# A change to a kernel

A Trainium2 kernel in raw Bass. Each change is traced through the code before it is run; then its result is given, and at the end why.

## The inputs

From the reference program:

~~~python
D_MODEL = 1024
BATCH = 1
SEQ = 512
DEPTH = 1
DEC_BATCH = 8
DEC_SEQ = 1
PAST_LEN = 2048
PAGE_SIZE = 128
H_A = 4
DK_A = 128
DV_A = 128
W_QK_A = H_A * DK_A
W_V_A = H_A * DV_A
C_CONV = 2 * W_QK_A + W_V_A
CONV_W = 4
CHUNK = 64
H_B = 8
HD_B = 64
W_B = H_B * HD_B
MOBA_BLOCK = 256
MOBA_TOPK = 3
Q_BLOCK = 64
ROPE_THETA = 500000.0
ROT_DIM = HD_B // 4
D_FF = 4 * D_MODEL
EPS = 1e-6
SPLIT_SIZES = (C_CONV, W_V_A, H_A, H_A, W_B, W_B, W_B, D_MODEL, D_MODEL)
N_IN = C_CONV + W_V_A + 2 * H_A + 3 * W_B + 2 * D_MODEL
F32 = jnp.float32
kernel_name = 'hybrid_gated_delta_moba_step'
_drawn_inputs = setup_inputs
def setup_inputs(seed: int = 0) -> dict:
    key = jax.random.key(seed)
    keys = jax.random.split(key, 20)
    n_pages = PAST_LEN // PAGE_SIZE
    n_pool = (DEC_BATCH * n_pages * 5) // 4
    def normal(k, shape, scale):
        return jax.random.normal(k, shape, F32) * scale
    def gain(k, shape):
        return 1.0 + normal(k, shape, 0.02)
    perm = jax.random.permutation(keys[4], n_pool)
    page_table = perm[:DEC_BATCH * n_pages].reshape(DEC_BATCH, n_pages).astype(jnp.int32)
    dt = jnp.exp(jax.random.uniform(keys[9], (DEPTH, H_A), F32, math.log(1e-3), math.log(1e-1)))
    return {
        'x_prompt': normal(keys[0], (BATCH, SEQ, D_MODEL), 1.0),
        'x_sample': normal(keys[1], (DEC_BATCH, DEC_SEQ, D_MODEL), 1.0),
        'cache_k': normal(keys[2], (DEPTH, n_pool, PAGE_SIZE, H_B, HD_B), 1.0),
        'cache_v': normal(keys[3], (DEPTH, n_pool, PAGE_SIZE, H_B, HD_B), 1.0),
        'page_table': page_table,
        'state_delta': normal(keys[5], (DEPTH, DEC_BATCH, H_A, DK_A, DV_A), 0.05),
        'state_conv': normal(keys[6], (DEPTH, DEC_BATCH, CONV_W - 1, C_CONV), 1.0),
        'norm1_w': gain(keys[7], (DEPTH, D_MODEL)),
        'w_in': normal(keys[8], (DEPTH, D_MODEL, N_IN), D_MODEL ** -0.5),
        'conv_w': normal(keys[10], (DEPTH, CONV_W, C_CONV), CONV_W ** -0.5),
        'a_log': jnp.log(jax.random.uniform(keys[11], (DEPTH, H_A), F32, 1.0, 16.0)),
        'dt_bias': dt + jnp.log(-jnp.expm1(-dt)),
        'delta_norm_w': gain(keys[12], (DEPTH, DV_A)),
        'w_proj_a': normal(keys[13], (DEPTH, W_V_A, D_MODEL), W_V_A ** -0.5),
        'w_proj_b': normal(keys[14], (DEPTH, W_B, D_MODEL), W_B ** -0.5),
        'w_out': normal(keys[15], (DEPTH, D_MODEL, D_MODEL), D_MODEL ** -0.5),
        'norm2_w': gain(keys[16], (DEPTH, D_MODEL)),
        'w_up': normal(keys[17], (DEPTH, D_MODEL, D_FF), D_MODEL ** -0.5),
        'w_down': normal(keys[18], (DEPTH, D_FF, D_MODEL), D_FF ** -0.5),
        'norm_f_w': gain(keys[19], (D_MODEL,)),
    }
def setup_inputs(seed=0):
    import zlib
    import numpy as np
    out = dict(_drawn_inputs(seed))
    spreads = {}
    factors = {'delta_norm_w': 65.478,
     'norm2_w': 9.353,
     'norm_f_w': 23.397,
     'cache_k': 4.447,
     'cache_v': 4.073}
    for name, (base, spread) in spreads.items():
        noise = np.random.default_rng([zlib.crc32(name.encode()), seed]).standard_normal(out[name].shape)
        drawn = base * np.exp(spread * noise) if base else spread * noise
        out[name] = jnp.asarray(drawn.astype(out[name].dtype))
    for name, factor in factors.items():
        out[name] = (out[name] * factor).astype(out[name].dtype)
    return out
~~~

## The kernel

This version passes the check below. Parts that the changes do not touch are left out, as marked.

~~~python
from contextlib import ExitStack
import numpy as np
import concourse.bass as bass
from concourse import mybir
ALU = mybir.AluOpType
ACT = mybir.ActivationFunctionType
AX = mybir.AxisListType
F32 = mybir.dt.float32
F32R = mybir.dt.float32r
I32 = mybir.dt.int32
U8 = mybir.dt.uint8
P = 128
DM = 1024
SEQ = 512
NS = 8
NT = SEQ + NS
KT = DM // P
# ... lines 18 to 21 left out
CC = 3 * HA * DA
CW = 4
HB, DB = 8, 64
WB = HB * DB
NBLK = 8
TOPK = 3
ROT = DB // 4
HALF = ROT // 2
DFF = 4 * DM
EPS = 1e-6
# ... lines 32 to 38 stand in the diff
Q_SCALE = DA ** -0.5
C_Z, C_BA, C_Q, C_K, C_V, C_GA, C_GB = 1536, 2048, 2056, 2568, 3080, 3592, 4616
# ... lines 41 to 43 left out
N1 = len(UNITS1)
U_GATE = N1
U_MERGE = U_GATE + 16
# ... lines 47 to 70 left out
    return order
GROUPS = NS * NPAGE // 2
# ... lines 73 to 79 stand in the diff
def constants():
    i = np.arange(P)
# ... lines 82 to 103 left out
class Link:
    def __init__(self, eng, sem):
        self.eng, self.sem, self.n = eng, sem, 0
    def __call__(self, ins):
        self.n = self.n + 1
        ins.then_inc(self.sem, 1)
        self.eng.wait_ge(self.sem, self.n)
def hybrid_step(nc, const_f, const_m, x_prompt, x_sample, cache_k, cache_v, page_table, state_delta, state_conv,
# ... lines 112 to 119 left out
    with ExitStack() as ctx:
        pos = [16512]
        def at(name, shape, dt=F32, offset=None):
            size = int(np.prod(shape[1:])) * (1 if dt == U8 else 4)
            if offset is None:
                offset = pos[0]
                pos[0] += (size + 31) // 32 * 32
            return nc.alloc_sbuf_tensor_at(name, shape, dt, offset=offset)
# ... lines 128 to 130 left out
        w_low = at("w_low", [P, 2, KT, P], F32R)
        sq_ = at("sqb", [P, 2, HA, DA], F32, split_at)
        vb1 = at("vb1", [P, WB], F32, split_at + 12800)
        xh = at("xh", [P, KT, NT], F32R)
        xl = at("xl", [P, KT, NT], F32R)
        hw = at("hw", [P, KT, NT], F32, split_at + 16384)
        yy = at("yy", [P, 4, DM], F32, split_at + 16384 + 16640)
        ht_at = pos[0]
        ht = at("ht", [P, KT, NT])
        gate_a = at("gate_a", [P, 8, NT], F32, ht_at)
        prob = at("prob", [P, 2, 512], F32, ht_at)
# ... lines 142 to 148 stand in the diff
        pt = at("pt", [1, P], I32)
        alog = at("alog", [P, HA])
# ... lines 151 to 163 left out
        tail = at("tail", [P, 12, 3 + NS])
# ... lines 165 to 186 left out
        onb_h = at("onb_h", [P, 4, NT], F32R)
        onb_l = at("onb_l", [P, 4, NT], F32R)
# ... lines 189 to 207 left out
        tm = at("tm", [P, NCH, CC], F32, r1 + 28672)
# ... lines 209 to 212 left out
        zs = at("zs", [P, 4, NT], F32, r1 + 53248)
        mts = at("mts", [NS, 3 * WB], F32, r1 + 53248)
        mq = at("mq", [P, 2, NT], F32, r1 + 77952)
# ... lines 216 to 242 left out
        ps = ctx.enter_context(nc.psum_tensor("ps", [P, 8 * 512], F32))
        def bank(b, n=512, rows=P):
            return ps[0:rows, b * 512:b * 512 + n]
        def unit_ps(b):
            return ps[:, b * 1024 + 256:b * 1024 + 256 + NT]
        ident, ones = cf[:, K_ID:K_ID + P], cf[:, K_ONE:K_ONE + P]
# ... lines 249 to 259 left out
        a_own, v_own, g_own = sem("a_own"), sem("v_own"), sem("g_own")
        w_split_hi, w_split_lo, unit_done = sem("w_split_hi"), sem("w_split_lo"), sem("unit_done")
        unit_out = sem("unit_out")
        names = """x_squares eps_set x_roots y_ready y_turned ht_turned ht_out xn_ready xh_out xl_out mq_turned mt_out mts_out vn_out rope_k
            k_prod k_red tap_out conv_out th_out silu_out tm_turned tm_out qk_turned qk_out att_sums att_max att_exp pt_turned
            pt_out att_pv onb_h_out onb_l_out sel_turned pv_done sq_out sq_red gu_ready gb_sums
# ... lines 266 to 270 left out
            hw_out yf_sums yf_root yf_inv ys_out ys_done y_act y_dve v_scaled vb_masked vb_turned vb_out att_norm att_turned""".split()
        S = {n: sem(n) for n in names}
        once = {
# ... lines 274 to 280 stand in the diff
        }
        once_sem = {engine: sem(f"{engine}_steps") for engine in once}
        once_at = {name: (engine, i) for engine, steps in once.items() for i, name in enumerate(steps)}
        once_done = dict.fromkeys(once, 0)
        def did(name):
            engine, i = once_at[name]
            assert once_done[engine] == i, name
            once_done[engine] += 1
            return once_sem[engine], 1
        def done(name):
            engine, i = once_at[name]
            return once_sem[engine], i + 1
# ... lines 293 to 307 left out
        def load_unit(eng, u):
            if u >= 4:
                eng.wait_ge(S_lo, u - 3)
            for half, src in enumerate(w_source(u)):
                eng.dma_start(w_raw[:, u % 4, 4 * half:4 * half + 4, :], src).then_inc(w_landed[u % 4], 16)
        S_hi, S_lo = w_split_hi, w_split_lo
        def split_high(act, u, base=0):
            s = u % 4
            act.wait_ge(w_landed[s], 32 * (u // 4 + 1) + base * 8)
            if not isinstance(base, int) or base + u >= 2:
                act.wait_ge(unit_done, base + (u - 1))
            act.activation(w_high[:, u % 2], w_raw[:, s], ACT.Copy).then_inc(S_hi, 1)
        def split_low(dve, u, base=0):
            dve.wait_ge(S_hi, base + (u + 1))
            dve.tensor_tensor(w_low[:, u % 2], w_raw[:, u % 4], w_high[:, u % 2].bitcast(F32),
                              ALU.subtract).then_inc(S_lo, 1)
        def product(pe, u, out, rhs_h, rhs_l, ks=range(KT), before_k=None, first=0, whole=None):
            n, last = whole or len(ks), None
            for i, k in enumerate(ks):
                if before_k is not None:
                    before_k(i)
                for w, x in ((w_high, rhs_h), (w_high, rhs_l), (w_low, rhs_h)):
                    for a, b in ((0, 256), (256, NT)):
                        last = pe.matmul(out[:, a:b], w[:, u % 2, k, :], x[:, i, a:b],
                                         start=(first + i == 0 and w is w_high and x is rhs_h),
# ... lines 333 to 343 stand in the diff
        def token_half(ap, half):
            return ap[:, 256 * half:256 * half + 256]
# ... lines 346 to 352 stand in the diff
        @block.sync
        def _(sp):
# ... lines 355 to 435 left out
            with sp.Fori(0, 4) as g:
                for i in range(16):
                    sp.wait_ge(S_lo, g * 16 + (U_MLP + i - 3))
# ... lines 439 to 452 left out
            sp.wait_ge(stored_kv, 16 * 4)
            sp.wait_ge(stored_cs, 16 * 2)
# ... lines 455 to 462 stand in the diff
            def by_head(ap):
                return ap.rearrange("p (h d) -> p h d", h=HA)
            def wide(ap):
                return bc(ap.rearrange("p (h o) -> p h o", o=1), [P, HA, DA])
            for stage, c in delta_order():
                if stage == "turn":
                    q, k, vv = (by_head(tm[:, c, i * 512:(i + 1) * 512]) for i in range(3))
                    if c == 0:
                        g.wait_ge(*done("gate_ready"))
                        g.wait_ge(S["tm_out"], 12)
# ... lines 473 to 485 left out
        def _(act):
# ... lines 487 to 490 left out
            act.dma_start(wr[R_CW:R_CW + 48, :], conv_w[0].rearrange("i (t p) -> (i t) p", p=P)).then_inc(wr_landed, 16)
# ... lines 492 to 506 left out
            for half in range(2):
                act.wait_ge(S["y_turned"], 3 + 2 * half)
                for i, k in enumerate(SPLIT_ORDER):
                    act.wait_ge(S["xl_out"], KT * half + max(i, 1))
                    A(token_half(xh[:, k], half), turned_half(k, half), ACT.Copy,
                      scale=fw[:, R_N1 + k:R_N1 + k + 1]).then_inc(S["xh_out"], 1)
            split_high(act, 1)
            def kept_raw(i):
                t, part = divmod(i, 2)
                n = P if t < 4 else NS
                act.wait_ge(S["ht_turned"], i + 1)
                A(ht[:, 4 * part:4 * part + 4, t * P:t * P + n],
                  bank(7).rearrange("p (k c) -> p k c", k=4)[:, :, 0:n], ACT.Copy).then_inc(S["ht_out"], 1)
            def turned_out(m):
                act.wait_ge(S["mq_turned"], m + 1)
                if m == 8:
                    act.wait_ge(*done("masks_out"))
                src = bank(4 + m % 2).rearrange("p (t c) -> p t c", t=4)
                dst = mtqk[:, :, m * P:(m + 1) * P] if m < 8 else mtv[:, :, (m - 8) * P:(m - 7) * P]
# ... lines 526 to 532 stand in the diff
            def head_out(n):
                act.wait_ge(S["qk_turned"], n + 1)
                A((qt if n < 4 else kt)[:, n % 4], bank(7), ACT.Copy, scale=ATT_SCALE if n < 4 else 1.0)\
                    .then_inc(S["qk_out"], 1)
            for u, (kind, j, _) in enumerate(UNITS1[:U_C]):
                split_high(act, u + 2)
                act.wait_ge(unit_done, u + 1)
                if kind in "qkv":
                    m = m_of[u]
                    if m >= 2:
                        act.wait_ge(S["mq_turned"], m - 1)
                    A(mq[:, m % 2], mix_ps(u), ACT.Copy).then_inc(unit_out, 1)
                    if kind == "v":
                        act.wait_ge(unit_out, u + 1)
                        A(vnew_s[:, j], mq[:, m % 2, SEQ:NT], ACT.Copy).then_inc(S["vn_out"], 1)
                        act.wait_ge(S["vn_out"], j + 1)
                else:
# ... lines 550 to 555 stand in the diff
                if u == 4:
                    act.wait_ge(S["ht_out"], 10)
                    act.dma_start(ht_dram, ht[:]).then_inc(ht_kept, 16)
                if u == 7:
                    act.wait_ge(*done("ba_out"))
                    A(beta[:], ba[:, :, 0:HA], ACT.Tanh, scale=0.5).then_inc(*did("sig_out"))
                    link(A(alog[:], alog[:], ACT.Exp))
                    act.wait_ge(*done("sp_in"))
# ... lines 564 to 603 stand in the diff
                if n >= 2:
                    act.wait_ge(S["pt_turned"], n - 1)
                A(prob[:, n % 2, 0:N], score_bank(n, N), ACT.Exp, bias=nbias[:, n % 3:n % 3 + 1],
                  accum_out=rs[:, n:n + 1]).then_inc(S["att_exp"], 1)
            def attention_high(c):
# ... lines 609 to 617 stand in the diff
            act.dma_start(k_sample[0].rearrange("b s h d -> (b s) (h d)"), mts[:, WB:2 * WB])\
                .then_inc(stored_kv, 16)
            act.wait_ge(ht_kept, 16)
            exp_scores(0)
# ... lines 622 to 634 stand in the diff
                    else:
                        z_tanh(m)
                    if 1 <= m <= NC12:
                        conv_turned_out(m - 1)
                    split_high(act, U_C + m + 2)
                elif 2 <= n <= 2 * NC12:
                    conv_tanh((n - 2) // 2)
                if n == 1:
                    act.wait_ge(S["mt_out"], 12)
                    act.wait_ge(S["mts_out"], 12)
                    act.dma_start(v_prompt[0, 0].rearrange("(t p) h d -> p t (h d)", p=P), mtv[:])\
# ... lines 646 to 652 stand in the diff
                u = U_GATE + n
                if n < 4:
                    load_unit(act, u + 4)
                act.wait_ge(unit_done, u + 1)
                if n not in (6, 7):
                    split_high(act, u + 2)
                if n == 0:
                    act.wait_ge(S["pt_turned"], NA)
# ... lines 661 to 666 stand in the diff
            act.wait_ge(*done("tail_turned"))
            act.wait_ge(S["k_prod"], GROUPS)
            A(cst[:], ps[0:3 + NS, 5 * 512:5 * 512 + CC], ACT.Copy).then_inc(*did("tail_out"))
            act.wait_ge(*done("tail_out"))
# ... lines 671 to 673 left out
            A(lg[:], lg[:], ACT.Exp, scale=ATT_SCALE).then_inc(*did("lg_exp"))
            A(own[:], own[:], ACT.Exp, scale=ATT_SCALE).then_inc(*did("own_exp"))
            act.wait_ge(*done("gc_out"))
            A(egc[:], gc[:], ACT.Exp).then_inc(*did("egc_out"))
            for c in range(NCH):
                A(sq4[:, c].rearrange("p a d -> p (a d)"), tm[:, c, 0:2 * HA * DA], ACT.Square).then_inc(S["sq_out"], 1)
# ... lines 680 to 682 left out
            A(qks[:], qks[:], ACT.Sqrt).then_inc(*did("ssr_out"))
# ... lines 684 to 687 left out
            for stage, c in delta_order():
# ... lines 689 to 698 left out
                elif stage == "turn":
                    act.wait_ge(S["q_turned"], c + 1)
                    A(Dm[:, p], by_head(bank(4 + 2 * p)), ACT.Copy).then_inc(S["qt_out"], 1)
                    act.wait_ge(S["ktr_turned"], c + 1)
                    A(Em[:, p], by_head(bank(5 + 2 * p)), ACT.Copy).then_inc(S["kt_out"], 1)
                    act.wait_ge(S["qg_turned"], c + 1)
                    A(qgt[:, p], by_head(bank(p)), ACT.Copy).then_inc(S["qgt_out"], 1)
                elif stage == "start":
                    act.wait_ge(S["e_turned"], c + 1)
                    A(Em[:, p], by_head(bank(4 + 2 * p)), ACT.Copy).then_inc(S["e_out"], 1)
                elif stage.startswith("left"):
                    act.wait_ge(S[f"lv_q{p}"], n_lv)
                    A(sq_[:, p], by_head(bank(p)), ACT.Copy).then_inc(S[f"lv_q_out{p}"], 1)
                elif stage == "inverse_k":
                    act.wait_ge(S["wt_sums"], c + 1)
                    A(Dm[:, p], by_head(bank(p)), ACT.Copy).then_inc(S["wt_out"], 1)
                elif stage == "new_v":
# ... lines 716 to 718 left out
                    A(vnew[:], by_head(bank(4 + 2 * p)), ACT.Copy).then_inc(S["vn_new"], 1)
# ... lines 720 to 725 left out
                elif stage == "keep_out":
# ... lines 727 to 729 left out
                    A(ona_h[:, :, c * P:(c + 1) * P], An[:, p], ACT.Copy).then_inc(S["ona_h_out"], 1)
# ... lines 731 to 807 left out
        def _(v):
            link = Link(v, v_own)
            TT, TS, STT = v.tensor_tensor, v.tensor_scalar, v.scalar_tensor_tensor
            link(v.memset(ba[:], 0.0))
            v.memset(eps[:], EPS).then_inc(S["eps_set"], 1)
            for i, t in enumerate(TILES):
# ... lines 814 to 817 left out
                if i == 1:
                    v.wait_ge(*done("fw_turned"))
                    link(v.tensor_copy(fw[:], ps[:, 1024:1024 + R_N]))
                    TS(fw[:, R_CW:R_NF], fw[:, R_CW:R_NF], 0.5, None, ALU.mult).then_inc(*did("fw_out"))
# ... lines 822 to 829 left out
            TT(xl[:, :, SEQ:NT], xn[:, 0, 0:KT * NS].rearrange("p (k b) -> p k b", k=KT),
               xh[:, :, SEQ:NT].bitcast(F32), ALU.subtract).then_inc(S["xl_out"], 1)
            split_low(v, 0)
            for half in range(2):
                for i, k in enumerate(SPLIT_ORDER):
                    v.wait_ge(S["xh_out"], KT * half + i + 2)
                    STT(token_half(xl[:, k], half), turned_half(k, half), fw[:, R_N1 + k:R_N1 + k + 1],
                        token_half(xh[:, k], half).bitcast(F32), ALU.mult, ALU.subtract).then_inc(S["xl_out"], 1)
            split_low(v, 1)
            v.wait_ge(*done("scr_turned"))
            for i in range(3):
                ins = v.tensor_copy(xp4[:, :, :, i],
                                    bank(5, 12 * 24).rearrange("p (t b i) -> p t b i", t=12, i=3)[:, :, :, i])
                if i == 2:
                    ins.then_inc(*did("scr_out"))
# ... lines 845 to 856 left out
            def rotate(x, cos, sin, tmp):
# ... lines 858 to 864 left out
                return TT(x2, ts[2], ts[3], ALU.add)
            def sample_rotate(first):
                x = mts[:, first:first + WB].rearrange("b (h d) -> b h d", d=DB)
# ... lines 868 to 870 left out
            def prompt_rotate(half):
                x = mtqk[:, :, half * WB:(half + 1) * WB].rearrange("p t (h d) -> p t h d", d=DB)
                tmp = [rtmp[:, i].rearrange("p (t h d) -> p t h d", t=4, d=HALF) for i in range(2)]
                c4 = [bc(rope[:, 0:4, o:o + HALF].rearrange("p t (o d) -> p t o d", o=1), [P, 4, HB, HALF])
                      for o in (0, HALF)]
                return rotate(x, c4[0], c4[1], [tmp[0][:, :, 0:8], tmp[0][:, :, 8:16], tmp[1][:, :, 0:8], tmp[1][:, :, 8:16]])
# ... lines 877 to 883 stand in the diff
                    if back < 3:
                        link(ins)
                    else:
                        ins.then_inc(S["conv_out"], 1)
# ... lines 888 to 897 stand in the diff
                split_low(v, u + 2)
                if u > 0 and UNITS1[u - 1][0] in "qkv":
                    m = (u - 1) - (1 if u - 1 > 4 else 0)
                    v.wait_ge(S["mq_turned"], m + 1)
                    v.tensor_copy(mts[:, m * P:(m + 1) * P], bank(6, P, NS)).then_inc(S["mts_out"], 1)
                if u == 4:
                    v.wait_ge(S["mts_out"], 4)
# ... lines 905 to 909 left out
                if u in (6, 10):
                    v.wait_ge(S["ht_out"], 10)
                    v.wait_ge(S["mt_out"], 4 if u == 6 else 8)
                    prompt_rotate(u // 10).then_inc(S["rope_k"], 1)
                    v.wait_ge(S["rope_k"], 1 + u // 10)
                if u == 11:
                    v.wait_ge(S["mts_out"], 8)
# ... lines 917 to 925 left out
                if u == 8:
                    v.wait_ge(*done("sp_out"))
                    link(TS(gg[:], gg[:], 0.0, None, ALU.max))
                    link(TT(gg[:], gg[:], gt[:], ALU.add))
                    link(TT(gg[:], gg[:], bc(alog[:].rearrange("p (o h) -> p o h", o=1), [P, 5, HA]), ALU.mult))
                    link(TS(gg[:], gg[:], -1.0, None, ALU.mult))
                    v.wait_ge(*done("sig_out"))
                    link(TS(beta[:], beta[:], 0.5, 0.5, ALU.mult, ALU.add))
                    TS(nbeta[:], beta[:], -1.0, None, ALU.mult).then_inc(*did("gate_ready"))
                reduce_keys(n_red, keys_in_unit(u))
# ... lines 936 to 942 stand in the diff
                if q_t:
                    v.wait_ge(S["att_norm"], q_t)
                link(v.reciprocal(rrs[:], rs[:, HB * q_t:HB * (q_t + 1)]))
# ... lines 946 to 952 stand in the diff
                v.wait_ge(S["att_sums"], n + 1)
                link(TT(score_bank(n)[:, N - P:N], score_bank(n)[:, N - P:N], cf[:, K_CAUS:K_CAUS + P], ALU.add))
# ... lines 955 to 958 left out
            v.wait_ge(S["mq_turned"], 12)
            v.tensor_copy(mts[:, 11 * P:12 * P], bank(6, P, NS)).then_inc(S["mts_out"], 1)
            maxima(0)
            maxima(1)
            for n in range(NA):
                q_t, h = divmod(n, HB)
# ... lines 965 to 967 left out
                if n % 2 and m < NC12:
                    conv(m)
                if n % 2 == 0 and n:
                    split_low(v, U_C + m + 2)
                reduce_keys(n_red, keys_in_step(n))
                n_red += keys_in_step(n)
                if n % 2 == 0 and n:
                    if m < NC12:
                        conv_silu(m)
                    else:
# ... lines 978 to 984 stand in the diff
            normalise_rows(3)
            attention_low(3)
            for i in range(GATES_KEYS):
                share = (GROUPS - n_red) // (GATES_KEYS - i)
                split_low(v, U_GATE + i + 2)
                reduce_keys(n_red, share)
                n_red += share
            for half in range(2):
# ... lines 993 to 995 left out
                ins = v.tensor_reduce(s1[:, 8 + 4 * half:12 + 4 * half], src, AX.X, ALU.add)
                if half:
                    ins.then_inc(*did("sel_red"))
# ... lines 999 to 1031 left out
            TT(lg[:].rearrange("p b h g -> p (b h g)"), lg[:].rearrange("p b h g -> p (b h g)"), ps[:, 4 * 512:6 * 512],
               ALU.add).then_inc(*did("lg_biased"))
            v.wait_ge(*done("lg_exp"))
            link(v.tensor_reduce(s1[:], lg[:].rearrange("p b h g -> p (b h) g"), AX.X, ALU.add))
            v.wait_ge(*done("own_exp"))
# ... lines 1037 to 1044 left out
            for c in range(NCH):
                v.wait_ge(S["sq_out"], c + 1)
                v.tensor_reduce(qks[:, c], sq4[:, c], AX.X, ALU.add).then_inc(S["sq_red"], 1)
# ... lines 1048 to 1079 left out
            for stage, c in delta_order():
# ... lines 1081 to 1102 left out
                elif stage == "products":
# ... lines 1104 to 1106 left out
                    for h in range(HA):
                        ins = STT(An[:, p, h], head4(bank(4 + 2 * p))[:, h], nbeta[:, c, h:h + 1], An[:, p, h],
# ... lines 1109 to 1127 left out
                elif stage == "new_state":
# ... lines 1129 to 1131 left out
                    else:
# ... lines 1133 to 1135 left out
                        for h in range(HA):
                            ins = STT(st[:, (c + 1) % 2, h], st[:, c % 2, h], glx[:, c, h:h + 1],
# ... lines 1138 to 1147 left out
                elif stage == "keep_out":
                    v.wait_ge(S["on_turned"], c + 1)
                    for h in range(HA):
                        ins = STT(An[:, p, h], head4(bank(4 + 2 * p))[:, h], fw[:, R_DN:R_DN + 1],
# ... lines 1152 to 1303 left out
            for t, turned, first in ((3, 2, 3072), (1, 5, 0)):
                v.wait_ge(S["yt_turned"], turned)
                TS(yy[:, t], ps[:, first:first + DM], rstd[:, t:t + 1], None, ALU.mult).then_inc(S["y_dve"], 1)
        @block.tensor
        def _(pe):
            mm, tr = pe.matmul, pe.transpose
            def turn4(dst_bank, srcs, n=P):
                for i, s in enumerate(srcs):
                    last = tr(bank(dst_bank)[:, i * P:(i + 1) * P], s, ident)
                return last
            pe.wait_ge(id_landed, 16)
            for i, t in enumerate(TILES):
# ... lines 1316 to 1323 left out
                if t == 4:
                    pe.wait_ge(wr_landed, 16 * 5)
                    tr(ps[:, 1024:1024 + R_N], wr[:], cf[0:R_N, K_ID:K_ID + R_N]).then_inc(*did("fw_turned"))
            def turn_raw(i):
                t, part = divmod(i, 2)
# ... lines 1329 to 1331 left out
                else:
                    pe.wait_ge(unit_out, 1)
# ... lines 1334 to 1337 left out
            def first_unit():
                pe.wait_ge(S["xl_out"], 1 + KT)
                for half, (a, b) in enumerate(((0, 256), (256, NT))):
                    for i, k in enumerate(SPLIT_ORDER):
                        if half:
                            pe.wait_ge(S["xl_out"], 1 + KT + i + 1)
# ... lines 1344 to 1347 left out
                last.then_inc(unit_done, 1)
# ... lines 1349 to 1352 left out
            def turn_moba(m):
                u = m if m < 4 else m + 1
                pe.wait_ge(unit_out, u + 1)
                if m >= 2:
                    pe.wait_ge(S["mt_out"], m - 1)
                if m >= 1:
                    pe.wait_ge(S["mts_out"], m)
                if m == 1:
                    pe.wait_ge(*done("scr_out"))
                turn4(4 + m % 2, [mq[:, m % 2, t * P:(t + 1) * P] for t in range(4)])
                tr(bank(6, P, NS), mq[:, m % 2, SEQ:NT], ident).then_inc(S["mq_turned"], 1)
            def turn_conv(j):
# ... lines 1365 to 1372 stand in the diff
                    pe.wait_ge(*done("ba_out"))
                pe.wait_ge(S["rope_k"], 1 + n // 4)
                if n:
                    pe.wait_ge(S["qk_out"], n)
                turn4(7, [mtqk[:, t, n * P:(n + 1) * P] for t in range(4)]).then_inc(S["qk_turned"], 1)
            for u, (kind, j, _) in enumerate(UNITS1[:U_C]):
                pe.wait_ge(S_lo, u + 1)
                if u >= 2:
                    pe.wait_ge(unit_out, u - 1)
                if u == 0:
                    first_unit()
                elif u <= 5:
                    product(pe, u, unit_ps(u % 2), xh, xl,
# ... lines 1386 to 1392 stand in the diff
                    for t in range(5):
                        n = P if t < 4 else NS
                        last = tr(bank(7)[0:n, 8 * t:8 * t + 8], baf[:, t * P:t * P + n], cf[0:8, K_ID:K_ID + 8])
                    last.then_inc(*did("ba_turned"))
# ... lines 1397 to 1420 stand in the diff
                              whole=KT, first=first)
                if last == KT:
                    end.then_inc(unit_done, 1)
            def scores(n):
                q_t, h = divmod(n, HB)
# ... lines 1426 to 1468 stand in the diff
                    turn_rows_out(n // HB - 1)
# ... lines 1470 to 1483 stand in the diff
            for n in range(1, GATES_KEYS):
                gate(n)
            pe.wait_ge(S["k_red"], GROUPS)
            pe.wait_ge(*done("tail_out"))
            for b in range(NS):
                last = tr(bank(4 + b // 4)[:, (b % 4) * P:(b % 4 + 1) * P], lg[:, b].rearrange("p h g -> p (h g)"), ident)
# ... lines 1490 to 1492 left out
            tr(bank(6, P, NS), s1[:, 0:8], ident)
            tr(bank(6, 2 * P, NS)[:, P:2 * P], s1[:, 8:16], ident).then_inc(*did("sel2_turned"))
# ... lines 1495 to 1509 left out
            pe.wait_ge(*done("lg_exp"))
# ... lines 1511 to 1539 left out
            for stage, c in delta_order():
# ... lines 1541 to 1543 left out
                def part(i):
# ... lines 1545 to 1664 left out
            for j in range(8):
# ... lines 1666 to 1671 left out
                product(pe, u, unit_ps(u % 2), mh, ml,
                        before_k=(lambda k: pe.wait_ge(S["ml_out"], k + 1)) if j == 0 else None).then_inc(unit_done, 1)
# ... lines 1674 to 1736 left out
~~~

## The check

Each version is built for the chip and then run in the instruction-level simulator with its race detector on. The run must end, and the outputs must be finite and agree with the reference within bounds. A version can fail by a data race, a semaphore race, a deadlock, NaN or inf, wrong values, a read of memory that it has not written, or a refusal by the build. The simulator fills memory that was never written with NaN and refuses most reads of bytes that still belong to an earlier tile.

## Change 1, to the kernel above

~~~diff
--- before.py
+++ after.py
@@ -32,7 +32,7 @@
 BIG = 1e30
 CHUNK = 128
 NCH = SEQ // CHUNK
-NORM_AT, TURN_AT, HIGH_AT, LOW_AT = 1, 2, 3, 4
+NORM_AT, TURN_AT = 0, 2
 GATES_KEYS = 6
 NA = HB * SEQ // P
 ATT_SCALE = DB ** -0.5
@@ -73,7 +73,7 @@
 U_C, U_Z, U_TURN = 13, 25, 7
 NC12, NWOVEN = U_Z - U_C, N1 - U_C
 def keys_in_unit(u):
-    return 0 if u < 8 else 2
+    return 0 if u < 8 else 3
 def keys_in_step(n):
     return 2 if n % 8 == 5 else 1
 R_N1, R_N2, R_CW, R_DN, R_NF, R_N = 0, 8, 16, 64, 65, 73
@@ -142,7 +142,6 @@
         probt = at("probt", [P, 2, 512], F32, ht_at + 4096)
         cvr = at("cvr", [P, 2, SEQ], F32, ht_at + 8192)
         att_n = at("att_n", [P, WB], F32, ht_at + 12288)
-        th = at("th", [P, SEQ], F32, ht_at + 14336)
         cf = at("cf", [P, K_N])
         cm = at("cm", [P, 2, LEVELS, P], U8)
         fw = at("fw", [P, R_N])
@@ -274,7 +273,7 @@
             "vector": """fw_out scr_out masks_out rope_q ba_out sp_in gate_ready own_out z_out0 z_out1 z_out2 z_out3 sel_red bias_ready
                 lg_biased row_sums den_out gc_out ssr_in sm_conv sm_silu sm_ms sm_bd sm_decay sm_dlt sm_bdo
                 sm_oms sm_on os_ready os_l inv_ready""".split(),
-            "scalar": """sig_out sp_out tails_kept z_th0 z_th1 z_th2 z_th3 tail_out lg_exp own_exp egc_out ssr_out sm_tanh sm_sq sm_root sm_bdin
+            "scalar": """sig_out sp_out tail_out lg_exp own_exp egc_out ssr_out sm_tanh sm_sq sm_root sm_bdin
                 sm_t1o sm_osq sm_oroot sm_oh os_h""".split(),
             "tensor": """fw_turned scr_turned ba_turned tail_turned sel2_turned bias_sums den_sums gc_sums sm_sums
                 sm_bsums sm_kv sm_o sm_osum ss_sums""".split(),
@@ -333,11 +332,10 @@
                                          stop=(first + i == n - 1 and w is w_low), skip_group_check=True)
             return last
         def score_bank(n, cols=512):
-            return bank(n % 2, cols)
-        def rows_bank(q_t):
-            return bank(5 + 2 * (q_t % 2))
-        def woven_ps():
-            return unit_ps(1)
+            return bank(4 + n % 2, cols)
+        turn_bank, rows_bank = bank(6), bank(7)
+        def woven_ps(m):
+            return unit_ps((U_C + m) % 2)
         def turned_half(k, half):
             first = 2048 * (1 - half) + 256 * k
             return ps[:, first:first + 256]
@@ -346,7 +344,7 @@
         def mix_ps(u):
             return unit_ps(u % 2 if u else 3)
         def gate_ps(n):
-            return unit_ps(n % 2)
+            return unit_ps((U_GATE + n) % 2)
         def value_page(r, i):
             return 4 * (2 * (r % 2) + i) + r // 2
         block = ctx.enter_context(nc.Block())
@@ -455,8 +453,19 @@
         @block.gpsimd
         def _(g):
             g.wait_ge(qb_landed, 16)
+            behind = {}
+            taken = 0
+            for u in range(U_C):
+                behind[taken + 1] = u + 3
+                taken += keys_in_unit(u)
+            for n in range(NA):
+                if n and n % 2 == 0:
+                    behind[taken + keys_in_step(n)] = U_C + 2 + n // 2
+                taken += keys_in_step(n)
             for b in range(NS):
                 for r in range(8):
+                    if b * 8 + r in behind and b:
+                        g.wait_ge(S_lo, behind[b * 8 + r])
                     g.wait_ge(kv_landed[r % 4], b * 64 + 32 * (r // 4 + 1))
                     g.tensor_tensor(ring[:, r % 4], ring[:, r % 4], bc(qb[:, b:b + 1, :], [P, 2, WB]), ALU.mult)\
                         .then_inc(S["k_prod"], 1)
@@ -526,7 +535,7 @@
                 A(dst, src, ACT.Copy).then_inc(S["mt_out"], 1)
             def conv_turned_out(j):
                 act.wait_ge(S["tm_turned"], j + 1)
-                A(tm[:, :, j * P:(j + 1) * P], bank(6).rearrange("p (t c) -> p t c", t=4), ACT.Copy)\
+                A(tm[:, :, j * P:(j + 1) * P], turn_bank.rearrange("p (t c) -> p t c", t=4), ACT.Copy)\
                     .then_inc(S["tm_out"], 1)
             m_of = {u: (j if kind == "q" else 4 + j if kind == "k" else 8 + j)
                     for u, (kind, j, _) in enumerate(UNITS1) if kind in "qkv"}
@@ -550,6 +559,8 @@
                     A(baf[:], unit_ps(u % 2)[0:8, :], ACT.Copy).then_inc(unit_out, 1)
                 if u - 1 in m_of:
                     turned_out(m_of[u - 1])
+                if u == 12:
+                    head_out(5)
                 if u < 5:
                     kept_raw(2 * u)
                     kept_raw(2 * u + 1)
@@ -564,40 +575,27 @@
                     link(A(gt[:], gt[:], ACT.Exp, scale=-1.0))
                     A(gt[:], gt[:], ACT.Ln, bias=1.0).then_inc(*did("sp_out"))
                 if U_TURN <= u:
-                    head_out(u - U_TURN)
-            def unit_raw(m):
+                    head_out(u - U_TURN + u // 12)
+            def conv_taps(m):
                 act.wait_ge(unit_done, U_C + m + 1)
-                if m < 2:
-                    act.wait_ge(S["mq_turned"], 11 + m)
-                elif m - 2 < NC12:
-                    act.wait_ge(S["conv_out"], m - 1)
-                else:
-                    act.wait_ge(*done(f"z_out{m - 2 - NC12}"))
-                A(mq[:, m % 2], woven_ps(), ACT.Copy).then_inc(unit_out, 1)
-            def conv_taps(m):
-                act.wait_ge(unit_out, U_C + m + 1)
                 if m >= 2:
                     act.wait_ge(S["tm_turned"], m - 1)
-                A(cvr[:, m % 2], mq[:, m % 2, 0:SEQ], ACT.Copy, scale=fw[:, R_CW + 36 + m:R_CW + 37 + m])\
+                A(cvr[:, m % 2], woven_ps(m)[:, 0:SEQ], ACT.Copy, scale=fw[:, R_CW + 36 + m:R_CW + 37 + m])\
                     .then_inc(S["tap_out"], 1)
-                ins = A(tail[:, m], mq[:, m % 2, SEQ - 3:NT], ACT.Copy)
-                if m == NC12 - 1:
-                    ins.then_inc(*did("tails_kept"))
+                A(tail[:, m], woven_ps(m)[:, SEQ - 3:NT], ACT.Copy).then_inc(unit_out, 1)
             def conv_tanh(m):
                 act.wait_ge(S["conv_out"], m + 1)
-                if m:
-                    act.wait_ge(S["silu_out"], m)
-                A(th[:], cvr[:, m % 2], ACT.Tanh).then_inc(S["th_out"], 1)
+                act.wait_ge(unit_out, U_C + m + 1)
+                A(woven_ps(m)[:, 0:SEQ], cvr[:, m % 2], ACT.Tanh).then_inc(S["th_out"], 1)
             def z_tanh(m):
-                act.wait_ge(unit_out, U_C + m + 1)
-                A(zs[:, m - NC12], mq[:, m % 2], ACT.Tanh, scale=0.5)\
-                    .then_inc(*did(f"z_th{m - NC12}"))
+                act.wait_ge(unit_done, U_C + m + 1)
+                A(zs[:, m - NC12], woven_ps(m), ACT.Tanh, scale=0.5).then_inc(unit_out, 1)
             def turned_probs(n):
                 act.wait_ge(S["pt_turned"], n + 1)
                 if n >= 2:
                     act.wait_ge(S["att_pv"], n - 1)
                 M = (n // HB + 1) * P
-                A(probt[:, n % 2, 0:M], bank(4, M), ACT.Copy).then_inc(S["pt_out"], 1)
+                A(probt[:, n % 2, 0:M], bank(6, M), ACT.Copy).then_inc(S["pt_out"], 1)
             def exp_scores(n):
                 N = (n // HB + 1) * P
                 act.wait_ge(S["att_max"], n + 1)
@@ -609,9 +607,10 @@
                 act.wait_ge(S["att_turned"], c + 1)
                 if c == 0:
                     act.wait_ge(stored_kv, 64)
-                A(onb_h[:, :, c * P:(c + 1) * P], rows_bank(c).rearrange("p (t c) -> p t c", t=4),
+                A(onb_h[:, :, c * P:(c + 1) * P], turn_bank.rearrange("p (t c) -> p t c", t=4),
                   ACT.Copy).then_inc(S["onb_h_out"], 1)
             turned_out(11)
+            head_out(7)
             act.wait_ge(S["rope_k"], 3)
             act.dma_start(k_prompt[0, 0].rearrange("(t p) h d -> p t (h d)", p=P), mtqk[:, :, WB:])\
                 .then_inc(stored_kv, 16)
@@ -622,13 +621,9 @@
             for n in range(NA):
                 q_t, h = divmod(n, HB)
                 m = (n - 1) // 2
-                if n % 2:
-                    unit_raw(m)
-                if n < 2:
-                    head_out(6 + n)
+                turned_probs(n)
                 if n + 1 < NA:
                     exp_scores(n + 1)
-                turned_probs(n)
                 if n % 2:
                     if m < NC12:
                         conv_taps(m)
@@ -646,7 +641,7 @@
                         .then_inc(stored_kv, 16)
                     act.dma_start(v_sample[0].rearrange("b s h d -> (b s) (h d)"), mts[:, 2 * WB:])\
                         .then_inc(stored_kv, 16)
-                if h == HIGH_AT and q_t >= 1:
+                if h == TURN_AT and q_t >= 1:
                     attention_high(q_t - 1)
             attention_high(3)
             def gate(n):
@@ -661,6 +656,7 @@
                     act.wait_ge(S["att_pv"], NA)
                     act.wait_ge(S["tm_turned"], NC12)
                     act.wait_ge(S["att_turned"], 4)
+                    act.wait_ge(*done("z_out2"))
                 A((gate_a if n < 8 else gate_b)[:, n % 8], gate_ps(n), ACT.Tanh, scale=0.5).then_inc(S["gate_out"], 1)
             for n in range(GATES_KEYS):
                 gate(n)
@@ -877,7 +873,7 @@
             def conv(m):
                 v.wait_ge(S["tap_out"], m + 1)
                 v.wait_ge(unit_out, U_C + m + 1)
-                c, x = cvr[:, m % 2], mq[:, m % 2]
+                c, x = cvr[:, m % 2], woven_ps(m)
                 w = [fw[:, R_CW + 12 * i + m:R_CW + 12 * i + m + 1] for i in range(CW)]
                 for back in (1, 2, 3):
                     ins = STT(c[:, back:SEQ], x[:, 0:SEQ - back], w[3 - back], c[:, back:SEQ], ALU.mult, ALU.add)
@@ -888,10 +884,11 @@
             def conv_silu(m):
                 v.wait_ge(S["th_out"], m + 1)
                 v.wait_ge(S["conv_out"], m + 1)
-                STT(cvr[:, m % 2], th[:], 1.0, cvr[:, m % 2], ALU.add, ALU.mult).then_inc(S["silu_out"], 1)
+                STT(cvr[:, m % 2], woven_ps(m)[:, 0:SEQ], 1.0, cvr[:, m % 2], ALU.add, ALU.mult)\
+                    .then_inc(S["silu_out"], 1)
             def z_silu(m):
-                v.wait_ge(*done(f"z_th{m - NC12}"))
-                STT(zs[:, m - NC12], zs[:, m - NC12], 1.0, mq[:, m % 2], ALU.add, ALU.mult)\
+                v.wait_ge(unit_out, U_C + m + 1)
+                STT(zs[:, m - NC12], zs[:, m - NC12], 1.0, woven_ps(m), ALU.add, ALU.mult)\
                     .then_inc(*did(f"z_out{m - NC12}"))
             n_red = 0
             for u, (kind, j, _) in enumerate(UNITS1[:U_C]):
@@ -936,7 +933,7 @@
                 n_red += keys_in_unit(u)
             def attention_low(c):
                 v.wait_ge(S["onb_h_out"], c + 1)
-                TT(onb_l[:, :, c * P:(c + 1) * P], rows_bank(c).rearrange("p (t c) -> p t c", t=4),
+                TT(onb_l[:, :, c * P:(c + 1) * P], turn_bank.rearrange("p (t c) -> p t c", t=4),
                    onb_h[:, :, c * P:(c + 1) * P].bitcast(F32), ALU.subtract).then_inc(S["onb_l_out"], 1)
             def normalise_rows(q_t):
                 v.wait_ge(S["att_exp"], HB * (q_t + 1))
@@ -946,7 +943,7 @@
                 if q_t:
                     v.wait_ge(S["att_turned"], q_t)
                 v.wait_ge(S["att_pv"], HB * (q_t + 1))
-                TT(att_n[:].rearrange("p (h d) -> p h d", h=HB), rows_bank(q_t).rearrange("p (h d) -> p h d", h=HB),
+                TT(att_n[:].rearrange("p (h d) -> p h d", h=HB), rows_bank.rearrange("p (h d) -> p h d", h=HB),
                    bc(rrs[:].rearrange("p (h o) -> p h o", o=1), [P, HB, DB]), ALU.mult).then_inc(S["att_norm"], 1)
             def maxima(n):
                 N = (n // HB + 1) * P
@@ -978,7 +975,7 @@
                         z_silu(m)
                 if h == NORM_AT and q_t >= 1:
                     normalise_rows(q_t - 1)
-                if h == LOW_AT and q_t >= 1:
+                if h == TURN_AT and q_t >= 1:
                     attention_low(q_t - 1)
             split_low(v, U_GATE + 1)
             z_silu(NWOVEN - 1)
@@ -1365,8 +1362,7 @@
                 pe.wait_ge(S["silu_out"], j + 1)
                 if j:
                     pe.wait_ge(S["tm_out"], j)
-                else:
-                    pe.wait_ge(S["mts_out"], 12)
+                pe.wait_ge(S["pt_out"], 2 * j + 4)
                 turn4(6, [cvr[:, j % 2, t * P:(t + 1) * P] for t in range(4)]).then_inc(S["tm_turned"], 1)
             def turn_moba_heads(n):
                 if n == 0:
@@ -1386,7 +1382,8 @@
                             before_k=lambda k: turn_raw(2 * u - 2 + k // 4) if k in (2, 6) else None)\
                         .then_inc(unit_done, 1)
                 else:
-                    product(pe, u, unit_ps(u % 2), xh, xl).then_inc(unit_done, 1)
+                    product(pe, u, unit_ps(u % 2), xh, xl,
+                            before_k=lambda k: turn_moba_heads(5) if u == 12 and k == 4 else None).then_inc(unit_done, 1)
                 if u == 5:
                     pe.wait_ge(unit_out, 5)
                     pe.wait_ge(S["ht_out"], 10)
@@ -1397,24 +1394,29 @@
                 if u >= 1 and UNITS1[u - 1][0] in "qkv":
                     turn_moba((u - 1) - (1 if u - 1 > 4 else 0))
                 if U_TURN <= u:
-                    turn_moba_heads(u - U_TURN)
-            def half_unit(i):
-                m, second = divmod(i, 2)
+                    turn_moba_heads(u - U_TURN + u // 12)
+            def quarter_unit(i):
+                m, part = divmod(i, 4)
                 u = U_C + m
-                if not second:
+                if part == 0:
                     pe.wait_ge(S_lo, u + 1)
-                    pe.wait_ge(unit_out, u if m else u - 1)
-                first = 4 * second
-                end = product(pe, u, woven_ps(), xh[:, first:first + 4], xl[:, first:first + 4],
-                              range(first, first + 4), whole=KT, first=first)
-                if second:
+                    if m < 2:
+                        pe.wait_ge(unit_out, u - 1)
+                    elif m < NC12 + 2:
+                        pe.wait_ge(S["silu_out"], m - 1)
+                    else:
+                        pe.wait_ge(*done(f"z_out{m - 2 - NC12}"))
+                first = 2 * part
+                end = product(pe, u, woven_ps(m), xh[:, first:first + 2], xl[:, first:first + 2],
+                              range(first, first + 2), whole=KT, first=first)
+                if part == 3:
                     end.then_inc(unit_done, 1)
             def gate(n, first=0, last=KT):
                 u = U_GATE + n
                 if first == 0:
                     pe.wait_ge(S_lo, u + 1)
-                    if n == 1:
-                        pe.wait_ge(unit_out, N1)
+                    if n < 2:
+                        pe.wait_ge(*done(f"z_out{2 + n}"))
                     elif n >= 2:
                         pe.wait_ge(S["gate_out"], n - 1)
                 end = product(pe, u, gate_ps(n), xh[:, first:last], xl[:, first:last], range(first, last),
@@ -1426,43 +1428,50 @@
                 r, N = slice(64 * (h % 2), 64 * (h % 2) + 64), (q_t + 1) * P
                 if n >= 2:
                     pe.wait_ge(S["att_exp"], n - 1)
+                if n < 2:
+                    pe.wait_ge(S["mt_out"], 11 + n)
                 if n == 0:
-                    pe.wait_ge(unit_out, U_C)
-                if n < HB:
-                    pe.wait_ge(S["qk_out"], 5 + h // 2)
+                    pe.wait_ge(S["qk_out"], 8)
                 mm(score_bank(n, N), qt[r, h // 2, q_t * P:(q_t + 1) * P], kt[r, h // 2, 0:N], start=True, stop=True)\
                     .then_inc(S["att_sums"], 1)
             def turn_probs(n):
                 pe.wait_ge(S["att_exp"], n + 1)
                 if n >= 1:
                     pe.wait_ge(S["pt_out"], n)
+                else:
+                    pe.wait_ge(S["mts_out"], 12)
+                if n % HB == TURN_AT + 1 and n >= HB:
+                    pe.wait_ge(S["onb_l_out"], n // HB)
+                if n >= 4 and n % 2 == 0:
+                    pe.wait_ge(S["tm_out"], min(NC12, n // 2 - 1))
                 for t in range(n // HB + 1):
-                    last = tr(bank(4)[:, t * P:(t + 1) * P], prob[:, n % 2, t * P:(t + 1) * P], ident)
+                    last = tr(bank(6)[:, t * P:(t + 1) * P], prob[:, n % 2, t * P:(t + 1) * P], ident)
                 last.then_inc(S["pt_turned"], 1)
             def pv_prompt(n):
                 q_t, h = divmod(n, HB)
                 pe.wait_ge(S["pt_out"], n + 1)
-                if h == 0 and q_t >= 2:
-                    pe.wait_ge(S["onb_l_out"], q_t - 1)
-                if n == 0:
-                    pe.wait_ge(S["mt_out"], 12)
+                if h == 0 and q_t:
+                    pe.wait_ge(S["att_norm"], q_t)
                 for t in range(q_t + 1):
-                    last = mm(rows_bank(q_t)[:, h * DB:(h + 1) * DB], probt[:, n % 2, t * P:(t + 1) * P],
+                    last = mm(rows_bank[:, h * DB:(h + 1) * DB], probt[:, n % 2, t * P:(t + 1) * P],
                               mtv[:, t, h * DB:(h + 1) * DB], start=(t == 0), stop=(t == q_t), skip_group_check=True)
                 last.then_inc(S["att_pv"], 1)
             def turn_rows_out(q_t):
                 pe.wait_ge(S["att_norm"], q_t + 1)
-                turn4(5 + 2 * (q_t % 2), [att_n[:, t * P:(t + 1) * P] for t in range(4)]).then_inc(S["att_turned"], 1)
-            half_unit(0)
+                pe.wait_ge(S["pt_out"], min(NA, HB * (q_t + 1) + TURN_AT + 1))
+                turn4(6, [att_n[:, t * P:(t + 1) * P] for t in range(4)]).then_inc(S["att_turned"], 1)
+            quarter_unit(0)
+            quarter_unit(1)
             turn_moba(11)
+            turn_moba_heads(7)
             scores(0)
             scores(1)
             for n in range(NA):
-                if n < 2:
-                    turn_moba_heads(6 + n)
                 turn_probs(n)
                 if n + 2 < NA:
                     scores(n + 2)
+                if n + 1 < 2 * NWOVEN:
+                    quarter_unit(2 * n + 2)
                 if n >= 1:
                     pv_prompt(n - 1)
                 if n % HB == TURN_AT and n >= HB:
@@ -1470,14 +1479,14 @@
                 if n % 2 and 3 <= n <= 2 * NC12 + 1:
                     turn_conv((n - 3) // 2)
                 if n + 1 < 2 * NWOVEN:
-                    half_unit(n + 1)
+                    quarter_unit(2 * n + 3)
             gate(0)
             pv_prompt(NA - 1)
             turn_rows_out(3)
             pe.wait_ge(S["pt_out"], NA)
             pe.wait_ge(S["onb_l_out"], 4)
             pe.wait_ge(S["tm_out"], NC12)
-            pe.wait_ge(*done("tails_kept"))
+            pe.wait_ge(unit_out, U_C + NC12)
             for t in range(12):
                 last = tr(ps[0:3 + NS, 5 * 512 + t * P:5 * 512 + (t + 1) * P], tail[:, t, :], ident)
             last.then_inc(*did("tail_turned"))
~~~

### Trace

1. Hunks in order.
- Constants: NORM_AT 0 and TURN_AT 2 replace four names; `keys_in_unit` goes 2 to 3 for u >= 8.
- Buffer `th` goes; steps `tails_kept` and `z_th*` leave the scalar list.
- PSUM: scores to banks 4/5, `turn_bank` 6, `rows_bank` 7, woven units alternate `unit_ps(0/1)`, gates follow unit parity.
- GpSimd: waits on `S_lo` from table `behind`.
- ACT: heads 6 and 7 move earlier; `unit_raw` goes; taps, tail, tanh and z read or write PSUM directly; `turned_probs` precedes `exp_scores`; `attention_high` at h == 2; gate 0 waits `z_out2`.
- DVE: conv, silu and z read `woven_ps(m)`; normalise at h == 0; `attention_low` at h == 2.
- PE: heads(5) inside unit 12, quarter units, new waits in scores, turns, pv, gates and tail.

2. Unit parity. U_C = 13, U_Z = 25, and `z_out0..3` with NC12 = 12 make NWOVEN 16 and N1 29. Units of parity 0 fill columns 256..776 (banks 0, 1); parity 1 fills 1280..1800 (banks 2, 3). Unit 11 is in banks 2/3 and unit 12 in 0/1. m=0 (u=13) goes to 2/3 behind `pe.wait_ge(unit_out, u - 1)` = 12, so unit 11 is out. m=1 waits 13, so unit 12 is out. Both reuses are ordered.

3. Is a woven bank overwritten while still read? m=2 waits `silu_out` 1. That increment follows `th_out`, which follows `conv_out` 1 and `unit_out` 14, and the latter is on the tail copy. So all four readers and the tanh write finished. m=13 waits `silu_out` 12 (m=11), m=14 waits z_out0 (m=12), m=15 waits z_out1 (m=13). Gate 0 (u=29, banks 2/3) waits z_out2, m=14, also odd; gate 1 waits z_out3, m=15, even. Later gates wait `gate_out` n-1. Closed throughout.

4. Do ACT and DVE meet in one woven bank? `conv` waits `tap_out` and `unit_out` U_C+m+1, after both ACT reads. `conv_tanh` writes only after `conv_out`, whose increment is on the third tap, earlier taps being linked. `conv_silu` waits `th_out`. `z_silu` waits the `unit_out` that z_tanh now carries. ACT's next unit is in the other pair. The Trainium skill's bank collision rule is satisfied.

5. Operands: each STT has one PSUM tensor (woven) and one SBUF tensor (cvr or zs). The tanh output to PSUM is fp32. Both fit the skill's PSUM page, which allows VectorE one PSUM tensor input and requires 4-byte writes.

6. Quarter units. `quarter_unit(2 * n + 2)` and `(2 * n + 3)`: n=0 ends m=0, n=2 ends m=1, n=30 runs 62, 63 and ends m=15. The start flag falls only when first+i is 0, once for each of the two banks; the stop at 7. Interleaved transposes and scores are in banks 4 to 7, so no start clears a partial sum there. `xh[:, first:first+2]` is indexed by i = 0, 1 and w by k. Correct products.

7. Can heads(5) inside unit 12 deadlock? ACT at u=12 first does `split_high(14)`, needing unit_done 13, which needs heads(5). Heads(5) needs `qk_out` 5, supplied by head_out(4) at ACT u=11, and `rope_k` 2, supplied by DVE at u=10 from `mt_out` 8, which ACT reaches at u=9. No cycle. PE then does turn_moba(10) and heads(6), waiting qk_out 6; ACT runs turned_out(10), head_out(5), head_out(6). Heads(7) and head_out(7) follow turn 11 on both sides. Eight heads, each once.

8. Banks 4/5 at the handover. Turn 10 used bank 4, turn 11 bank 5. scores(0) waits `mt_out` 11, scores(1) waits 12; n=0 also waits `qk_out` 8, which covers kt, qt and bank 7. Later scores(n) wait att_exp n-1, the exp of n-2. The first pv reads mtv after the wait for 12, already passed on PE.

9. Bank 6 is now shared by four uses. turn_probs(0) waits `mts_out` 12, clearing the sample copy. turn_conv(0), n=3, waits `pt_out` 4, which is turned_probs(3). turn_probs(4) waits `tm_out` 1. For the middle, turn_conv(4) at n=11 waits pt_out 12, and turn_probs(12) waits tm_out 5. For the last, turn_conv(11) at n=25 waits 26, and turn_probs(26) waits 12. turn_rows_out(0) at n=10 waits pt_out 11; turn_probs(11) has n % 8 == 3 and waits `onb_l_out` 1. The low half waits `onb_h_out`, so ACT and DVE take turns. turn_rows_out(3) waits pt_out 32. Every handover is covered.

10. Bank 7 is no longer doubled. pv(8), issued at n=9, waits `att_norm` 1. DVE normalises at n=8 after `att_pv` 8, which is pv(7) at PE n=8, ahead of any wait for att_norm. pv(16) and pv(24) repeat this with 2 and 3. `att_n` is rewritten behind `att_turned`.

11. Cross-engine cycles in the attention loop. PE n=3, quarter 8: needs silu 1 (DVE n=2), th 1 (ACT n=2), conv 1 (DVE n=1), tap 1 (ACT n=1), unit 13 done (PE n=0). It needs S_lo 16, from DVE n=2 after ACT n=1's split_high(15). ACT n=3 turned_probs(3) needs PE's turn_probs(3), earlier in that step. ACT n=10 attention_high needs turn_rows_out at PE n=10, which needs att_norm from n=8. PE n=11 needs onb_l 1 from DVE n=10. At the end gate(0) needs S_lo 30 and z_out2, both DVE n=30, and pv(31) then frees normalise_rows(3). No dependence points forward.

12. GpSimd waits. Taken is 0 through u=8, so `behind` holds 1, 4, 7, 10, 13 with 11, 12, 13, 14, 15. Only products 8 and up wait. Product 10 needs S_lo 14, which DVE reaches at u=11 by split_low(13) before reducing 9..11. Product 13 needs 15, reached at u=12. Steps give 18:16, 20:17, 23:18; product 18 opens step n=3 and S_lo 16 comes at n=2. The same offset holds later. Keys total 15 + 36 = 51, and the gates take the remainder up to GROUPS through `share`. SP's key loads are left out, so their interleaving is unseen.

13. Removed names and tail. PE waits `unit_out` 25, carried by tail 11, in place of tails_kept. Tail turning writes banks 5, 6, 7: scores are out by pt_out 32, rows by att_norm 4, turned rows by onb_l 4. zs aliases mts: first z write at n=25, after attention_high(0) at n=10 waited stored_kv 64. Gate 0 reuses the ht region after pt_turned, att_pv, tm_turned and att_turned. cvr's slot reuse still waits tm_turned m-1. The nbias slot of n+2 was last read by exp n-1, and scores(n+2) already waits for att_exp n+1.

14. Later gates flip banks relative to before; the printed later product, on `mh` and `ml`, uses u % 2, consistent with them. The delta stages' first waits are left out and cannot be checked.

15. Forecast: no fault found in the printed lines. The riskiest access is the tanh written over the convolution's own PSUM banks; `act.wait_ge(S["conv_out"], m + 1)` with the following silu_out wait on PE closes it. What remains is the unseen SP order and the delta stages' waits. A pass is expected.

Verdict before the run: it passes the check (chance of passing: 83 in 100).

### Result

The version passed the check. It also gave the right result on a Trainium2 chip.

## Why change 1 passed

A near version failed with a data race:

~~~text
PsumBankConflict: PSUM bank conflict (core 0): DVE READ(ps) and the earlier Activation READ(ps) both use PSUM bank 3, partitions 0-31, and nothing orders them: the earlier instruction is Activation instruction #109 and engine DVE is only synchronized with Activation instructions through #108.
Prior Instruction I-3446 : ACT Activation out=[dt.float32@tail_82_set:[[132, 128], [1, 11]]] in=[dt.float32@ps_set+1789:[[4096, 128], [1, 11]], 0, 1, 0] func=ActivationFunctionType.Copy  update:S[unit_out]++1
[cut]
~~~

From that version to this one:

~~~diff
--- before.py
+++ after.py
@@ -873,5 +873,5 @@
             def conv(m):
                 v.wait_ge(S["tap_out"], m + 1)
-                v.wait_ge(unit_done, U_C + m + 1)
+                v.wait_ge(unit_out, U_C + m + 1)
                 c, x = cvr[:, m % 2], woven_ps(m)
                 w = [fw[:, R_CW + 12 * i + m:R_CW + 12 * i + m + 1] for i in range(CW)]
~~~

The likeliest break is ACT and DVE meeting in a convolution unit's PSUM, which `conv` now reads directly through `woven_ps(m)`. ACT reads that unit twice: the scaled tap into `cvr`, then the copy into `tail`. `tap_out` covers only the first. `v.wait_ge(unit_out, U_C + m + 1)` covers the second, since the tail copy now carries `.then_inc(unit_out, 1)`.

The near version waited on `unit_done` there, which says only that PE has finished. Its message fits: the earlier access is an ACT copy into `tail_82` from `ps_set+1789`, 11 columns wide, with DVE synchronized only through #108. For m=0 the unit starts at column 1280, and 1280 + 509 = 1789, in bank 3. #109 is therefore that tail copy, and #108 is likely the tap. The DVE reader is not named; it is likely the first `STT` of `conv(0)`.

The rule comes from the message and the Trainium skill's PSUM page: two engines must not use one bank and quadrant at once, reads against reads included. Other edges close the rest: `conv_out` before the tanh overwrites the columns, `th_out` before the silu, and `silu_out` or `z_out` before PE refills the pair. The near version on a chip: not run.

The trace in hindsight. Step 4 decided it. It names `tap_out` and `unit_out` U_C+m+1 "after both ACT reads", which is exactly the edge that the near version lacked. Step 15 ranks the tanh overwrite as riskiest and closes it with `conv_out`. That edge is real, but the near run shows the tail read as the place that breaks when its wait is changed.

The recount agrees: 15 + 36 = 51 keys, tail wait 13 + 12 = 25, and bank 6 waits of 4, 12 and 26.

Steps 12 and 14 left SP's key loads and the delta stages open because their lines are left out. The pass settles both for the simulator; the chip's right result is separate evidence.

To carry over. When a change lets two engines read a matmul result straight from PSUM instead of an SBUF copy, list every read by the first engine and check that the second engine's wait covers the last of them, because two reads of one bank and quadrant also conflict.
